# A change to a kernel

A Trainium2 kernel in raw Bass. Each change is traced through the code before it is run; then its result is given, and at the end why.

## The inputs

From the reference program:

~~~python
D_MODEL = 2048
BATCH = 1
SEQ = 256
DEPTH = 1
GRID_W = 64
N_META = 16
EPS = 1e-6
NEG_INF = -1e30
NA_HEADS = 8
NA_HEAD_DIM = 128
NA_WIN_ROWS = 8
NA_WIN_COLS = 16
NA_COL_BLOCK = 16
NA_KEY_COLS = NA_COL_BLOCK + NA_WIN_COLS
MLA_HEADS = 8
MLA_Q_RANK = 512
MLA_KV_RANK = 256
MLA_NOPE_DIM = 128
MLA_ROPE_DIM = 64
MLA_V_DIM = 128
MLA_QK_DIM = MLA_NOPE_DIM + MLA_ROPE_DIM
ROPE_THETA = 10000.0
Q_BLOCK = 128
D_FF = 5632
CONV_W = 3
NA_WIDTH = NA_HEADS * NA_HEAD_DIM
MLA_WIDTH = MLA_HEADS * MLA_V_DIM
D_MIX = NA_WIDTH + MLA_WIDTH
IN_COLS = 3 * NA_WIDTH + MLA_Q_RANK + MLA_KV_RANK + MLA_ROPE_DIM
IN_SPLITS = [NA_WIDTH, 2 * NA_WIDTH, 3 * NA_WIDTH, 3 * NA_WIDTH + MLA_Q_RANK, 3 * NA_WIDTH + MLA_Q_RANK + MLA_KV_RANK]
HEAD_DIM = 128
MOBA_HEADS = 8
MOBA_BLOCK = 256
MOBA_TOPK = 3
MOBA_Q_CHUNK = 32
SB_HEADS = 8
SB_Q_BLOCK = 128
POOL_WINDOWS = (2, 4, 8, 16)
POOL_GROUPS = len(POOL_WINDOWS)
POOL_GROUP = 256
POOL_WIDTH = POOL_GROUP * POOL_GROUPS
N_BRANCH = 3
def setup_inputs(seed=0):
    out = dict(first_inputs(seed))
    for name, value in second_inputs(seed + 1).items():
        if name != "x":
            out[name + "_2"] = value
    return out
def setup_inputs(seed=0):
    import zlib
    import numpy as np
    out = dict(_drawn_inputs(seed))
    spreads = {}
    factors = {'conv_b': 8.0,
     'norm_mix_2': 6.208,
     'norm_ffn_2': 17.829,
     'pool_scale_2': 8.0,
     'norm_final_2': 7.919,
     'rel_bias_2': 4.884}
    for name, (base, spread) in spreads.items():
        noise = np.random.default_rng([zlib.crc32(name.encode()), seed]).standard_normal(out[name].shape)
        drawn = base * np.exp(spread * noise) if base else spread * noise
        out[name] = __import__('jax').numpy.asarray(drawn.astype(out[name].dtype))
    for name, factor in factors.items():
        out[name] = (out[name] * factor).astype(out[name].dtype)
    return out
~~~

## The kernel

This version passes the check below. Parts that the changes do not touch are left out, as marked.

~~~python
from contextlib import ExitStack
import numpy as np
import concourse.bass as bass
from concourse import mybir
F32 = mybir.dt.float32
F32R = mybir.dt.float32r
ACT = mybir.ActivationFunctionType
ALU = mybir.AluOpType
AX_X = mybir.AxisListType.X
P = 128
D = 2048
DB = D // P
META = 16
SEQ = 256
L = META + SEQ
Q0 = META - 2
NQ = L - Q0
# ... lines 18 to 25 left out
FF = 5632
FFB = FF // P
# ... lines 28 to 31 left out
NA_WIDE = 216
ROPE = 64
# ... lines 34 to 39 left out
GC = 512
# ... lines 41 to 43 left out
SQ = 32
AHEAD = 2
CD = DB // 2
CF = FFB // 2
CH = HEADS // 2
CC = DB // 4
VEC_SIZES = dict(mix_g=DB, ffn_g=DB, conv_w=3 * FFB, conv_b=FFB, cq_g=CQB, ckv_g=CKVB, na_q_g=1,
                 na_k_g=1, q_nope_g=1, q_rope_g=1, k_nope_g=1, k_rope_g=1, out_g=DB, mix2_g=DB,
                 ffn2_g=DB, pool_scale=HEADS)
VEC = {name: sum(list(VEC_SIZES.values())[:i]) for i, name in enumerate(VEC_SIZES)}
NVEC = sum(VEC_SIZES.values())
# ... lines 55 to 57 left out
    def past(self, chunks, groups):
        return At(self.n + chunks, self.g + groups)
class Turn:
    def __init__(self, at, i, chunks, groups):
        assert chunks % RING == 0
        self.first, self.i, self.chunks, self.groups = at, i, chunks, groups
def chunks_behind(at, j=0):
    return at.n + j if isinstance(at, At) else at.i * at.chunks + (at.first.n + j)
def groups_behind(at, per, j=0):
    return at.g * per + j if isinstance(at, At) else at.i * (at.groups * per) + (at.first.g * per + j)
def shifted(at, chunks, groups):
    if isinstance(at, At):
        return at.past(chunks, groups)
    return Turn(at.first.past(chunks, groups), at.i, at.chunks, at.groups)
# ... lines 72 to 77 left out
def build(nc, hT, wts, vecs, ident, ones, tril, triu, cos_sin, na_bias, relT, onehot,
# ... lines 79 to 82 left out
    with ExitStack() as ctx:
        def sb(name, shape, dt=F32):
            return ctx.enter_context(nc.sbuf_tensor(name, shape, dt))
        def sem(name):
            return ctx.enter_context(nc.semaphore(name))
# ... lines 88 to 90 left out
        xs = sb("xs", [P, 2, DB, L], F32R)
        xh, xl = xs[:, 0], xs[:, 1]
# ... lines 93 to 95 left out
        vec = sb("vec", [P, NVEC])
        ident_s = sb("ident_s", [P, P])
        ones_s = sb("ones_s", [P, P])
        rstd = sb("rstd", [P, L])
        rs_a = sb("rs_a", [P, L])
        rs_b = sb("rs_b", [P, L])
        ss = sb("ss", [P, L])
        small = sb("small", [P, 4, 3])
        quads = sb("quads", [P, 2, 4, L])
        quad_a, quad_b = quads[:, 0], quads[:, 1]
        eps_s = sb("eps_s", [P, 1])
        roots = sb("roots", [P, 2])
# ... lines 108 to 110 left out
        def at(name, offset, shape, dt=F32):
            return nc.alloc_sbuf_tensor_at(name, shape, dt, offset=arena + offset)
# ... lines 113 to 160 left out
        bias = at("bias", 26112, [P, 3, NA_WIDE])
        bias2 = at("bias2", T0 + 4352, [P, 2, SEQ])
        acts = at("acts", 0, [P, 2, FFB, SEQ], F32R)
        acth, actl = acts[:, 0], acts[:, 1]
# ... lines 165 to 178 left out
        triu_s = sb("triu_s", [P, P])
        invc = sb("invc", [P, 4, META])
        ycs = at("ycs", 24576, [P, 2, HEADS, SEQ], F32R)
        ych, ycl = ycs[:, 0], ycs[:, 1]
# ... lines 183 to 189 stand in the diff
        mh, ml = ms[:, 0], ms[:, 1]
        def over_x(name, offset, shape):
            return nc.alloc_sbuf_tensor_at(name, shape, F32, offset=x_base + 4 * offset)
        y = over_x("y", 0, [P, 2, D])
        gain_row = over_x("gain_row", 2 * D, [P, D])
# ... lines 195 to 198 left out
        acc = ctx.enter_context(nc.psum_tensor("acc", [P, 4, 512], F32))
        aux = ctx.enter_context(nc.psum_tensor("aux", [P, 4, 512], F32))
        cos_s, sin_s, kpe, kpe_sq = (tab[:, k, :] for k in range(4))
        kpe_g = quad_b[0:ROPE, 3, :]
        raw_landed = [sem(f"raw_landed{s}") for s in range(RING)]
        hi_ready, lo_ready = sem("hi_ready"), sem("lo_ready")
        chunk_used = sem("chunk_used")
        block_done = sem("block_done")
        bank_free = sem("bank_free")
        group_out = sem("group_out")
        vec_landed, consts_landed, eps_ready = sem("vec_landed"), sem("consts_landed"), sem("eps_ready")
        h_half_landed = sem("h_half_landed")
        h_landed = [sem(f"h_landed{q}") for q in range(4)]
        warm_ready = sem("warm_ready")
        cq_scaled = sem("cq_scaled")
        xh_ready = sem("xh_ready")
        sq_ready, sq_used = sem("sq_ready"), sem("sq_used")
        x_ready = sem("x_ready")
        ss_ready, ss_sum, rs_ready = sem("ss_ready"), sem("ss_sum"), sem("rs_ready")
# ... lines 218 to 224 stand in the diff
        tables_landed = sem("tables_landed")
        pool_step, pool_ready = sem("pool_step"), sem("pool_ready")
        tri_ready = sem("tri_ready")
        roots_stored, roots_landed = sem("roots_stored"), sem("roots_landed")
        yb_hi, yb_ready = sem("yb_hi"), sem("yb_ready")
        m_sum, m_hi, m_ready = sem("m_sum"), sem("m_hi"), sem("m_ready")
        last_sum, last_turned = sem("last_sum"), sem("last_turned")
        row_landed, y_squared, y_times_g = sem("row_landed"), sem("y_squared"), sem("y_times_g")
        root_out, out_act, out_dve, stored = sem("root_out"), sem("out_act"), sem("out_dve"), sem("stored")
        STEPS = ("sqn", "sq", "sqa", "vc", "sums", "rs", "qk", "rt", "rh", "rl", "vtp", "vt", "scores", "sx", "exp", "p", "pt", "ptc", "ptd", "pv", "out", "done")
        S = {k: {s: sem(f"{k}_{s}") for s in STEPS} for k in ("na", "mla", "moba")}
        SB = {s: sem(f"sb_{s}") for s in ("copy", "z", "zs", "ln", "sp", "sh", "sl", "cum", "u", "exp", "a", "pv", "out", "done")}
# ... lines 237 to 257 left out
        MLA = Att("mla", QR, QT, L, KR, float(MLA_QK) ** -0.5, sx, pt, vt, osq, small, ss)
# ... lines 259 to 267 left out
        AT_OUTA = AT_OUTB.past(4 * CH, 4)
        AT_FFN = AT_OUTA.past(4 * CH, 4)
# ... lines 270 to 277 left out
        AT_FFN2 = AT_OUT2.past(4 * CD, 4)
        AT_DOWN2 = AT_FFN2.past(11 * 2 * CD, 22)
        AT_END = AT_DOWN2.past(4 * CF, 4)
        WIDE_FFN = 4
        WIDE_DOWN = WIDE_FFN + 11
        WIDE_IN2 = WIDE_DOWN + 4
# ... lines 284 to 291 stand in the diff
        NA_DMAS = 1
        MOBA_TURNS = ((0, 4, False), (4, 6, True), (6, HEADS, False))
        MOBA_LOADS = 2 * (P // COPIES) * 16
# ... lines 295 to 304 left out
        def in_turn(ap):
            return ap.rearrange("p (s a) -> p a s", s=2)
        def halves(ap):
            return ap.rearrange("p (s a) -> p s a", s=2)
        def bank(ob, n, rows=slice(0, P), first=0):
# ... lines 310 to 369 left out
        def _(pool):
# ... lines 371 to 408 left out
            for g, w in enumerate(WINDOWS):
                u = qkvu[:, 6 * HEADS + 2 * g:6 * HEADS + 2 * g + 2, :]
                src, step = u, 1
                while step < w:
# ... lines 413 to 415 left out
                    src, step = dst, 2 * step
# ... lines 417 to 427 left out
        def _(act):
# ... lines 429 to 437 left out
            def high_parts(at, count, first=0):
                for j in range(first, count):
                    high_part(at, j)
# ... lines 441 to 454 left out
            def exponentials(a, hd):
                act.wait_ge(a.s["sx"], hd + 1)
                src, scale = (aux, a.scale) if a is MLA else (a.sx, 1.0)
                for t in range(a.tiles):
                    n = a.spans[t]
                    last = act.activation(a.sx[0:a.rows, t, 0:n], src[0:a.rows, t, 0:n], ACT.Exp,
                                          bias=a.small[0:a.rows, 0, t:t + 1], scale=scale,
# ... lines 462 to 479 left out
            def outputs(a, hd, dst, gain):
                act.wait_ge(a.s["pv"], hd + 1)
                scale = vec[:, bass.ds(hd + gain, 1)]
# ... lines 483 to 496 left out
            def mla_rope_squares(hd):
                act.activation(sqr[:], flat(qrope[:, bass.ds(hd, 1), :]), ACT.Square)
                act.activation(qg[:], flat(qrope[:, bass.ds(hd, 1), :]), ACT.Copy,
                               scale=vec[0:ROPE, VEC["q_rope_g"]:VEC["q_rope_g"] + 1]).then_inc(MLA.s["sq"], 1)
# ... lines 501 to 542 left out
            def latent(at, k0, blocks, gain, c0):
                act.wait_ge(bank_free, groups_behind(at, 4, 4 + 4))
                for k in range(blocks):
                    act.activation(lath[:, k0 + k, c0:L], quad_a[:, k, c0:L], ACT.Copy,
                                   scale=vec[:, gain + k:gain + k + 1])
# ... lines 548 to 627 left out
            act.wait_ge(ss_sum, 3)
            act.activation(osq_na[:], aux[:, 3, Q0:L], ACT.Ln, scale=1.0 / (HEADS * P), bias=eps_s[:, 0:1])
            act.drain()
            act.activation(rs_a[:, 0:2], osq_na[:, 0:2], ACT.Exp, scale=-0.5)
            act.activation(by_column(rs_a[:, 2:NQ]), in_columns(osq_na[:, 2:NQ]), ACT.Exp, scale=-0.5).then_inc(rs_ready, 1)
            residual(AT_OUTA, 0, "ffn_g", slice(Q0, L), slice(Q0, L), CH, 1)
            with act.Fori(1, 4) as i:
                residual(Turn(AT_OUTA, i, CH, 1), i * 4, "ffn_g", slice(Q0, L), slice(Q0, L), CH, i + 1)
            def norm_in_first_group(at, k, done=0):
# ... lines 637 to 656 stand in the diff
                             slice(0, SEQ), CF, i * 2 + (WIDE_DOWN + k + 1))
            act.preload_act_table_set(LN_EXP)
            norm_in_first_group(AT_IN2, 5, 2)
            with act.Fori(1, 4) as i:
                high_parts(Turn(AT_IN2, i, CD, 1), CD)
            def values_by_token(at, dst):
                act.wait_ge(block_done, groups_behind(at, 3, 1))
                for t in range(2):
                    if t == 1:
                        act.wait_ge(chunk_used, chunks_behind(at, CD))
                    act.activation(dst[:, :, t * P:(t + 1) * P].rearrange("p (s e) d -> p s e d", e=2), token_values(t),
                                   ACT.Copy, scale=roots[:, t:t + 1]).then_inc(bank_free, 2)
# ... lines 669 to 673 left out
            act.wait_ge(group_out, WIDE_IN2S)
            def moba_head(at, i, by_token):
# ... lines 676 to 678 left out
                for j in range(CD):
# ... lines 680 to 684 left out
                    elif j == 5:
                        act.wait_ge(MOBA.s["pv"], i + 1)
                        act.activation(flat(yah[:, bass.ds(i, 1), :]), aux[:, 3, 0:SEQ], ACT.Copy).then_inc(MOBA.s["out"], 1)
                if by_token:
                    values_by_token(at, qkvu[:, bass.ds(i * 4 + 3 * HEADS, 4), :])
# ... lines 690 to 702 stand in the diff
            act.activation(ones_r[:], ones_s[:], ACT.Copy)
            act.activation(tril_r[:], tril_s[:], ACT.Copy).then_inc(tri_ready, 1)
            with act.Fori(0, 4) as i:
                at = Turn(AT_MERGEA, i, CD + CH, 2)
                for j in range(CD + CH):
# ... lines 708 to 714 left out
                    if step == 0:
                        act.wait_ge(SB["zs"], hd + 1)
                        act.activation(sbl[:], sbz[:], ACT.Abs)
                        act.drain()
                        act.activation(sbl[:], sbl[:], ACT.Exp, scale=-1.0)
                        act.drain()
                        act.activation(sbl[:], sbl[:], ACT.Ln, bias=1.0).then_inc(SB["ln"], 1)
                    elif j in (3, CD + 2):
                        act.wait_ge(SB["u"], hd + 1)
                        act.activation(sbl[:], sbz[:], ACT.Exp).then_inc(SB["exp"], 1)
                    elif step == 5:
                        act.wait_ge(SB["pv"], hd + 1)
                        act.activation(flat(ych[:, bass.ds(hd, 1), :]), aux[:, 3, 0:SEQ], ACT.Copy).then_inc(SB["out"], 1)
# ... lines 728 to 746 left out
            for g in range(2):
                high_part(AT_MERGEB, g)
                act.wait_ge(chunk_used, AT_POOL.n + g + 1)
# ... lines 750 to 755 left out
            with act.Fori(0, 3) as i:
# ... lines 757 to 759 left out
                act.activation(mh[:, bass.ds(i * 4, 4), :], turned[:], ACT.Copy).then_inc(m_hi, 1)
# ... lines 761 to 763 left out
            for b in range(2):
                last = act.activation(mh[:, 12 + 2 * b:14 + 2 * b, :].rearrange("p e n -> p (e n)"), aux[:, b, 0:2 * SEQ], ACT.Copy)
            last.then_inc(m_hi, 1)
            residual(AT_OUT2, 0, "ffn2_g", slice(META, L), slice(0, SEQ), CD, WIDE_OUT2 + 1, 3)
            with act.Fori(1, 4) as i:
# ... lines 769 to 775 stand in the diff
                return act.activation(y_sq[:, t, :], y[:, t, k * GC:(k + 1) * GC], ACT.Square, accum_out=sq_sums[:, t, k:k + 1])
            for k in range(4):
                at = AT_DOWN2.past(k * CF, k)
                if k:
                    high_parts(at, 3)
# ... lines 781 to 787 stand in the diff
                    act.wait_ge(y_times_g, 3)
                act.drain()
                act.activation(y_root[:, t:t + 1], sq_sums[:, t, 3:4], ACT.Ln, scale=1.0 / D, bias=sums_3[:, t:t + 1])
                act.drain()
                act.activation(y_root[:, t:t + 1], y_root[:, t:t + 1], ACT.Exp, scale=-0.5).then_inc(root_out, 1)
                act.drain()
                for k in range(2):
                    yk = y[:, t, k * GC:(k + 1) * GC]
                    act.activation(yk, yk, ACT.Copy, scale=y_root[:, t:t + 1]).then_inc(out_act, 1)
        @block.vector
        def _(dve):
            def low_part(at, j):
                j += AHEAD
                dve.wait_ge(hi_ready, chunks_behind(at, j + 1))
                if is_rope_keys(at, j):
                    dve.tensor_tensor(kpe_w[:, :, ROPE:2 * ROPE], rope_keys(slot_of(at, j)),
                                      kpe_w[:, :, 0:ROPE].bitcast(F32), ALU.subtract).then_inc(lo_ready, 1)
                    return
                dve.tensor_tensor(wlo[:, slot_of(at, j), :], raw[:, slot_of(at, j), :],
                                  whi[:, slot_of(at, j), :].bitcast(F32), ALU.subtract).then_inc(lo_ready, 1)
            def low_parts(at, count, first=0):
                for j in range(first, count):
                    low_part(at, j)
            def wait_block(at, chunks, ob):
                if ob < 3:
                    dve.wait_ge(block_done, groups_behind(at, 3, ob + 1))
                else:
                    dve.wait_ge(chunk_used, chunks_behind(at, chunks))
            def times_rms(at, chunks, dst, cols, scale=None):
                scale = rstd if scale is None else scale
                n = cols.stop - cols.start
                for ob in range(4):
                    wait_block(at, chunks, ob)
                    dve.tensor_tensor(halves(dst(ob)), bank(ob, n), halves(scale[:, cols]), ALU.mult)\
                        .then_inc(bank_free, 1)
            def sum_parts(at, chunks, dst, ahead=None):
                for ob in range(4):
                    wait_block(at, chunks, ob)
                    dve.tensor_reduce(halves(flat(dst[:, ob:ob + 1, :])), both_parts(ob), AX_X, ALU.add)\
                        .then_inc(bank_free, 1)
                if ahead:
                    low_part(*ahead)
                dve.drain()
            def sums_times_rms(at, chunks, dst, ahead=None, root=0):
                sum_parts(at, chunks, dst, ahead)
                if root:
                    dve.wait_ge(rs_ready, root)
                dve.tensor_tensor(dst, dst, rstd[:, META:L].unsqueeze(1).to_broadcast([P, 4, SEQ]), ALU.mult)\
                    .then_inc(group_out, 1)
# ... lines 837 to 841 left out
            def residual(at, b0, chunks, gain, cols, dst_cols, xh0, sq0, scale=None, done=2):
                low_parts(at, chunks, done)
                n = cols.stop - cols.start
                following = shifted(at, chunks, 1)
# ... lines 846 to 896 left out
            def outputs(a, hd, hi, lo, gain):
                dve.wait_ge(a.s["out"], hd + 1)
                scale = vec[:, bass.ds(hd + gain, 1)]
# ... lines 900 to 907 left out
                dve.tensor_tensor(a.ss[:, Q0:L], a.ss[:, Q0:L], a.osq[:], ALU.add).then_inc(a.s["done"], 1)
# ... lines 909 to 960 left out
                dve.sem_inc(a.s["done"], 1)
# ... lines 962 to 1043 left out
            for j in range(6 * CD):
                hd, step = j // 6, j % 6
                na = hd - 4
                def evict_group():
                    if j % CD == CD - 1:
                        half, part = divmod(j // CD, 3)
                        c0 = 0 if part else Q0
# ... lines 1051 to 1108 left out
            for hd in range(4, HEADS):
                at = AT_OUTB.past((hd - 4) * CH, hd - 4)
                if hd == 4:
                    outputs(MLA, HEADS - 1, mixbh, mixbl, VEC["out_g"] + HEADS)
                    dve.drain()
                    dve.sem_inc(ss_ready, 1)
# ... lines 1115 to 1126 left out
                if hd == 4:
                    dve.wait_ge(rs_ready, 2)
                    dve.memset(ss[:], 0.0)
                dve.drain()
                for ob in range(4):
                    wait_block(at, CH, ob)
                    dve.tensor_tensor(halves(oq[:, ob, :]), bank(ob, NQ), halves(rs_b[:, 0:NQ]), ALU.mult).then_inc(bank_free, 1)
            outputs(NA, HEADS - 1, mixah, mixal, VEC["out_g"])
            add_to_h(HEADS - 1)
            dve.drain()
            dve.sem_inc(ss_ready, 1)
            low_parts(AT_OUTA, 2)
            dve.wait_ge(rs_ready, 3)
            residual(AT_OUTA, 0, CH, "ffn_g", slice(Q0, L), slice(Q0, L), lambda b: DB + b, 5, rs_a)
            with dve.Fori(1, 4) as i:
# ... lines 1142 to 1194 stand in the diff
                             slice(META, L), slice(0, SEQ), lambda b: i * 8 + (2 * DB + 4 * k + b), i * 2 + (9 + k))
            low_parts(AT_IN2, CD, 2)
            sums_times_rms(AT_IN2, CD, qkvu[:, 0:4, :], None, 5)
            dve.memset(ss[:], 0.0)
            with dve.Fori(1, 4) as i:
# ... lines 1200 to 1204 left out
            def moba_head(at, i, by_token):
                for j in range(CD):
# ... lines 1207 to 1211 left out
                    elif j == 5:
                        dve.wait_ge(MOBA.s["out"], i + 1)
                        dve.tensor_tensor(flat(yal[:, bass.ds(i, 1), :]), aux[:, 3, 0:SEQ],
                                          flat(yah[:, bass.ds(i, 1), :]).bitcast(F32), ALU.subtract)\
                            .then_inc(MOBA.s["done"], 1)
# ... lines 1217 to 1268 left out
            def turn_over(first, last):
                for n in range(first, last):
                    a, c = n // 4 * SQ, n % 4
                    rows = slice(c * SQ, (c + 1) * SQ)
                    done = dve.transpose(turned[rows].rearrange("p e (t n) -> p t e n", t=2)[:, :, :, a:a + SQ],
                                         gated[a:a + SQ].rearrange("p t (e c k) -> p t e c k", e=4, k=SQ)[:, :, :, c, :])
                return done
# ... lines 1276 to 1299 left out
            with dve.Fori(0, 3) as i:
                at = Turn(AT_MERGEB.past(CD + CH, 2), i, CD + CH, 2)
                dve.drain()
# ... lines 1303 to 1309 left out
                dve.tensor_tensor(ml[:, bass.ds(i * 4, 4), :], turned[:], mh[:, bass.ds(i * 4, 4), :].bitcast(F32),
                                  ALU.subtract).then_inc(m_ready, 1)
# ... lines 1312 to 1316 left out
            for b in range(2):
                last = dve.tensor_tensor(ml[:, 12 + 2 * b:14 + 2 * b, :].rearrange("p e n -> p (e n)"), aux[:, b, 0:2 * SEQ],
                                         mh[:, 12 + 2 * b:14 + 2 * b, :].rearrange("p e n -> p (e n)").bitcast(F32), ALU.subtract)
            last.then_inc(m_ready, 1)
            residual(AT_OUT2, 0, CD, "ffn2_g", slice(META, L), slice(0, SEQ), lambda b: 3 * DB + b, 13, done=3)
# ... lines 1322 to 1328 stand in the diff
                              h[c:c + SQ, 4 * k:4 * k + 4, META:L].rearrange("p e (t a i) -> p t e a i", t=2, i=SQ)[:, :, :, a, :])
            def add_product(k, t):
                at = AT_DOWN2.past(k * CF, k)
                if t == 0:
                    dve.wait_ge(block_done, groups_behind(at, 3, 1))
                else:
                    dve.wait_ge(chunk_used, chunks_behind(at, CF))
                yk = halves(y[:, t, k * GC:(k + 1) * GC])
                dve.tensor_tensor(yk, in_order(acc[:, 2 * t + k % 2, 0:GC]), yk, ALU.add).then_inc(bank_free, 2)
            def times_g(k):
                dve.wait_ge(y_squared, k + 1)
                yk = y[:, :, k * GC:(k + 1) * GC]
# ... lines 1341 to 1349 stand in the diff
                        if k == 1:
                            dve.wait_ge(row_landed, 16)
# ... lines 1352 to 1359 stand in the diff
            for t in range(2):
                add_product(3, t)
                dve.wait_ge(root_out, t + 1)
# ... lines 1363 to 1367 left out
        def _(pe):
            def wide_chunk(at, j, chunks, x, x_hi, halfway=None):
                slot = slot_of(at, j)
                pe.wait_ge(lo_ready, chunks_behind(at, j + 1))
                for ob in range(4):
                    if halfway and ob == 2:
                        halfway()
                    if j == 0:
                        pe.wait_ge(bank_free, groups_behind(at, 4, ob + 1))
# ... lines 1377 to 1386 left out
                        else:
                            low()
                            last = high(False, True)
# ... lines 1390 to 1396 stand in the diff
                    if halfway and t == 1:
# ... lines 1398 to 1405 stand in the diff
                        kt = 2 * j + k
                        hi, lo = (weights_in_turn(w[:, slot, k * GC:(k + 1) * GC]) for w in (whi, wlo))
                        pe.matmul(dst, x[:, 0, kt, cols], hi, start=kt == 0, stop=False)
                        pe.matmul(dst, x[:, 1, kt, cols], hi, start=False, stop=False)
                        last = pe.matmul(dst, x[:, 0, kt, cols], lo, start=False, stop=kt == 2 * chunks - 1)
                    if j == chunks - 1 and t == 0:
                        last.then_inc(block_done, 3)
                last.then_inc(chunk_used, 1)
            def chunk(at, j, chunks, x_hi, x_lo, n, blocks=4, width=P, row=GC, per_chunk=2, halfway=None):
                slot = slot_of(at, j)
                pe.wait_ge(lo_ready, chunks_behind(at, j + 1))
                for ob in range(blocks):
                    if halfway and ob == 2:
                        halfway()
                    if j == 0:
                        pe.wait_ge(bank_free, groups_behind(at, 4, ob + 1))
# ... lines 1422 to 1429 left out
                    if j == chunks - 1 and ob < blocks - 1:
                        last.then_inc(block_done, 1 if ob < blocks - 2 else 5 - blocks)
                last.then_inc(chunk_used, 1)
            def group(at, chunks, *args, waits={}, **kwargs):
                for j in range(chunks):
                    if j in waits:
                        pe.wait_ge(*waits[j])
                    (wide_chunk if len(args) == 2 else chunk)(at, j, chunks, *args, **kwargs)
# ... lines 1438 to 1440 left out
            def norm_in_first_group(at, xs, x0):
                for j in range(CD):
                    if j % 2 == 0:
                        pe.wait_ge(x_ready, x0 + j // 2 + 1)
                    (wide_chunk if len(xs) == 2 else chunk)(at, j, CD, *xs)
                    if j == CD - 3:
                        token_sums(x_ready, x0 + 4)
# ... lines 1448 to 1454 left out
            def weigh_values(a, hd):
# ... lines 1456 to 1458 left out
                if a is NA:
                    def product(kt, q0, q1, start, stop):
# ... lines 1461 to 1477 left out
            def both(t, first=0):
                cols = slice(first, first + SEQ)
                return (lambda kt: t[:, :, kt, cols].rearrange("p k (s a) -> p k a s", s=2),
                        lambda kt: in_turn(t[:, 0, kt, cols]))
# ... lines 1482 to 1564 left out
            for j in range(6 * CD):
# ... lines 1566 to 1591 left out
                elif step == 5:
                    if na >= 0:
                        pe.wait_ge(NA.s["done"], na + 2)
# ... lines 1595 to 1597 left out
            for hd in range(4, HEADS):
# ... lines 1599 to 1603 left out
                for j in range(CH):
                    chunk(at, j, CH, xq(mixbh), xq(mixbl), NQ, halfway=finish_head if j == 3 else None)
                    if j == 0:
                        na_scores(hd)
                        pe.wait_ge(MLA.s["done"], HEADS + 1)
                    elif j == 1 and hd == 4:
                        token_sums(ss_ready, 1)
                    elif j == 2:
                        pe.wait_ge(rs_ready, 2)
                        na_values(hd)
                        transpose_probabilities(NA, hd)
            for j in range(CH):
                pe.wait_ge(NA.s["done"], 2 * j + 3)
                if j == 2:
                    token_sums(ss_ready, 2, ss_na)
# ... lines 1619 to 1638 stand in the diff
                group(Turn(AT_IN2, i, CD, 1), CD, *both(xs))
            for g in range(4, 6):
                for j in range(CD):
                    token_chunk(AT_IN2.past(g * CD, g), j, CD, xs)
            def moba_head(at, i, by_token):
                for j in range(CD):
# ... lines 1645 to 1648 left out
                    if j == 0:
                        pe.wait_ge(MOBA.s["qk"], i + 1)
                        pe.wait_ge(MOBA.s["done"], i + 1)
# ... lines 1652 to 1662 left out
            pe.wait_ge(MOBA.s["done"], HEADS + 1)
            pe.wait_ge(bank_free, 4 * AT_MERGEA.g + 2)
# ... lines 1665 to 1703 left out
            for g in range(2):
# ... lines 1705 to 1715 left out
                last.then_inc(chunk_used, 1)
            merge(AT_MERGEB, ybs, (yb_ready, 2))
            for j in range(CD):
                if j == 2:
                    pe.wait_ge(last_sum, 3)
                    for e in range(4):
                        for t in range(2):
                            last = pe.transpose(aux[:, e // 2, e % 2 * SEQ + t * P:e % 2 * SEQ + (t + 1) * P],
                                                gated[:, t, e * P:(e + 1) * P], ident_s[:])
                    last.then_inc(last_turned, 1)
                if j % 2 == 0:
                    pe.wait_ge(m_ready, j // 2 + 1)
# ... lines 1728 to 1734 stand in the diff
                cols = slice(t * P, (t + 1) * P)
                for n in range(2):
                    kt = 2 * j + n
                    hi, lo = (weights_in_turn(w[:, slot, n * GC:(n + 1) * GC]) for w in (whi, wlo))
                    pe.matmul(dst, acth[:, kt, cols], hi, start=kt == 0, stop=False)
                    pe.matmul(dst, actl[:, kt, cols], hi, start=False, stop=False)
                    last = pe.matmul(dst, acth[:, kt, cols], lo, start=False, stop=kt == 2 * CF - 1)
                if j == CF - 1 and t == 0:
                    last.then_inc(block_done, 3)
                elif t == 1:
                    last.then_inc(chunk_used, 1)
            for k in range(4):
                at = AT_DOWN2.past(k * CF, k)
                together = CF if k < 3 else CF - RING
                for j in range(together):
                    if k == 0 and j in (0, CF - 2):
                        pe.wait_ge(act_ready, 21 + (j > 0))
# ... lines 1752 to 1758 stand in the diff
                        pe.wait_ge(lo_ready, at.n + j + 1)
                        down_tile(at, k, j, t)
def _blocks(a, n):
    return np.ascontiguousarray(np.asarray(a).reshape(n, P).T)
def _chunks(w, c0, c1, rows=2, width=GC):
# ... lines 1764 to 1768 left out
def _rows_by_column(w):
    m = np.arange(GC)
    return w.reshape(-1, GC, w.shape[1])[:, m % 2 * (GC // 2) + m // 2].reshape(w.shape)
def _layout(inputs):
    f = {k: np.asarray(v) for k, v in inputs.items()}
    one = {k: f[k][0] for k in ("w_in", "w_q_up", "w_kv_up", "w_out", "w_gate", "w_up", "w_down", "w_in_2", "w_pool_2",
                                "w_br_a_2", "w_br_b_2", "w_br_c_2", "w_out_2", "w_gate_2", "w_up_2", "w_down_2")}
    stream = []
    def groups(w, lo=0, hi=None):
        for c in range(lo, w.shape[1] if hi is None else hi, GC):
            stream.append(_chunks(w, c, c + GC))
# ... lines 1780 to 1809 left out
    for b, name in ((2, "w_br_c_2"), (1, "w_br_b_2")):
        if b == 1:
            stream.append(wp.transpose(0, 3, 1, 2, 4).reshape(2, P, CE))
        for c in range(0, D, GC):
            groups(w2, gates + b * D + c, gates + b * D + c + GC)
            groups(one[name], c, c + GC)
    groups(_rows_by_column(one["w_out_2"]))
# ... lines 1817 to 1823 stand in the diff
        c = np.zeros((P, 1), np.float32)
        c[:n, 0] = a
        return c
    cols = dict(
        mix_g=_blocks(f["mix_norm_g"], DB), ffn_g=_blocks(f["ffn_norm_g"], DB),
        conv_w=_blocks(f["conv_w"], 3 * FFB), conv_b=_blocks(f["conv_b"], FFB),
# ... lines 1830 to 1877 left out
def kernel(**inputs):
# ... lines 1879 to 1883 left out
    for name in _ARGS:
        a = np.ascontiguousarray(given[name])
        arrays[f"in_{name}"] = a
        args.append(nc.dram_tensor(f"in_{name}", a.shape, F32, kind="ExternalInput").ap())
# ... lines 1888 to 1892 left out
~~~

## The check

Each version is built for the chip and then run in the instruction-level simulator with its race detector on. The run must end, and the outputs must be finite and agree with the reference within bounds. A version can fail by a data race, a semaphore race, a deadlock, NaN or inf, wrong values, a read of memory that it has not written, or a refusal by the build. The simulator fills memory that was never written with NaN and refuses most reads of bytes that still belong to an earlier tile. The race detector takes semaphore waits and drains, with what follows from them, as order. Queue order serves between TensorE's matmuls and transposes, except in the row-tile case below; on another engine it does not order a compute instruction's write after an earlier compute instruction's read, whatever the distance. It also counts as data races, when nothing orders them, two engines on one PSUM bank and 32-partition quadrant, reads included; two matmuls from different row tiles of one tiling mode into one bank and quadrant; and two Pool instructions in which different Q7 cores both read or both write the same 16 partitions, the cores being counted from each operand's start partition. A wait on an engine's compute instruction covers its earlier compute instructions. Most reads of SBUF or PSUM bytes last written under another tensor's name are refused, padding included.

## Change 1, to the kernel above

~~~diff
--- before.py
+++ after.py
@@ -183,7 +183,7 @@
         ybs = at("ybs", 40960, [P, 2, HEADS, SEQ], F32R)
         ybh, ybl = ybs[:, 0], ybs[:, 1]
         msum = at("msum", T0, [P, 4, 2, GC])
-        turned = at("turned", 0, [P, 4, SEQ])
+        turned = at("turned", 90496, [P, 4, SEQ])
         gate_s = spare[:, 0:2 * GC].rearrange("p (t c) -> p t c", t=2)
         gated = spare[:, 4 * L:4 * L + 2 * GC].rearrange("p (t c) -> p t c", t=2)
         ms = at("ms", T0 - 4 * DB * SEQ, [P, 2, DB, SEQ], F32R)
@@ -218,7 +218,7 @@
         lat_hi, lat_ready, lat_sum, lat_rs = sem("lat_hi"), sem("lat_ready"), sem("lat_sum"), sem("lat_rs")
         lat_added = sem("lat_added")
         silu_in, silu_out = sem("silu_in"), sem("silu_out")
-        act_hi, act_ready = sem("act_hi"), sem("act_ready")
+        act_hi, act_ready, act_turned = sem("act_hi"), sem("act_ready"), sem("act_turned")
         bias_landed, bias_free = sem("bias_landed"), sem("bias_free")
         dist_landed, dist_sum, dist_ready, dist_stored = (
             sem("dist_landed"), sem("dist_sum"), sem("dist_ready"), sem("dist_stored"))
@@ -284,8 +284,6 @@
         WIDE_IN2S = WIDE_IN2 + 4
         WIDE_MERGEA = WIDE_IN2S + 6
         WIDE_OUT2 = WIDE_MERGEA
-        WIDE_FFN2 = WIDE_OUT2 + 4
-        WIDE_DOWN2 = WIDE_FFN2 + 22
         assert nc.sbuf_base <= arena
         assert AT_END.n + RING == NCH
         NCONST = 3 * 16
@@ -637,20 +635,18 @@
                 high_parts(at, CD - 1, done)
                 inv_rms(rstd[:], aux[:, 3, 0:L], D, ss_sum, k, rs_ready)
                 high_part(at, CD - 1)
-            def ffn(start, turn0, k, before_silu, done, wide):
-                def turn(at, i, first):
-                    norm_in_first_group(at, k, first) if first else high_parts(at, CD, 2)
-                    high_parts(shifted(at, CD, 1), before_silu)
-                    act.wait_ge(silu_in, i + (turn0 + 1))
-                    act.activation(quad_b[:, :, 0:SEQ], quad_b[:, :, 0:SEQ], ACT.Silu).then_inc(silu_out, 1)
-                    high_parts(shifted(at, CD, 1), CD, before_silu)
-                    high_parts(shifted(at, 2 * CD, 2), 2)
-                    act.wait_ge(group_out, wide(i))
-                    act.activation(acth[:, bass.ds(i * 4, 4), :], quad_a[:, :, 0:SEQ], ACT.Copy).then_inc(act_hi, 1)
-                turn(start, 0, done)
-                with act.Fori(1, 11) as i:
-                    turn(Turn(start, i, 2 * CD, 2), i, 0)
-            ffn(AT_FFN, 0, 4, 3, 2, lambda i: i + (WIDE_FFN + 1))
+            def ffn_turn(at, i, first):
+                norm_in_first_group(at, 4, 2) if first else high_parts(at, CD, 2)
+                high_parts(shifted(at, CD, 1), 3)
+                act.wait_ge(silu_in, i + 1)
+                act.activation(quad_b[:, :, 0:SEQ], quad_b[:, :, 0:SEQ], ACT.Silu).then_inc(silu_out, 1)
+                high_parts(shifted(at, CD, 1), CD, 3)
+                high_parts(shifted(at, 2 * CD, 2), 2)
+                act.wait_ge(group_out, i + (WIDE_FFN + 1))
+                act.activation(acth[:, bass.ds(i * 4, 4), :], quad_a[:, :, 0:SEQ], ACT.Copy).then_inc(act_hi, 1)
+            ffn_turn(AT_FFN, 0, True)
+            with act.Fori(1, 11) as i:
+                ffn_turn(Turn(AT_FFN, i, 2 * CD, 2), i, False)
             with act.Fori(0, 2) as i:
                 for k in range(2):
                     residual(shifted(Turn(AT_DOWN, i, 2 * CF, 2), k * CF, k), i * 8 + 4 * k, "mix2_g", slice(META, L),
@@ -690,13 +686,13 @@
             for first, last, by_token in MOBA_TURNS:
                 with act.Fori(first, last) as i:
                     moba_head(Turn(AT_IN2S, i, CD, 1), i, by_token)
-            def gates_by_token(at):
+            def gates_by_token(at, func=ACT.Sigmoid):
                 act.wait_ge(bank_free, groups_behind(at, 4, 4))
                 act.wait_ge(block_done, groups_behind(at, 3, 1))
                 for t in range(2):
                     if t == 1:
                         act.wait_ge(chunk_used, chunks_behind(at, CD))
-                    act.activation(gate_s[:, t, :], acc[:, t, 0:GC], ACT.Sigmoid, scale=roots[:, t:t + 1])\
+                    act.activation(gate_s[:, t, :], acc[:, t, 0:GC], func, scale=roots[:, t:t + 1])\
                         .then_inc(bank_free, 2)
             act.wait_ge(MOBA.s["done"], HEADS + 1)
             act.wait_ge(tables_landed, 48)
@@ -769,7 +765,27 @@
                 residual(Turn(AT_OUT2, i, CD, 1), i * 4, "ffn2_g", slice(META, L), slice(0, SEQ), CD,
                          i + (WIDE_OUT2 + 1))
             act.preload_act_table_set(LN_EXP)
-            ffn(AT_FFN2, 11, 6, 1, 2, lambda i: i * 2 + (WIDE_FFN2 + 2))
+            def ffn2_rest(at):
+                gates_by_token(at, ACT.Silu)
+                high_parts(shifted(at, CD, 1), CD, 2)
+                high_parts(shifted(at, 2 * CD, 2), 2)
+            def turned_high(i):
+                act.wait_ge(act_turned, i + 1)
+                act.activation(acth[:, bass.ds(i * 4, 4), :], turned[:], ACT.Copy).then_inc(act_hi, 1)
+            high_parts(AT_FFN2, CD, 2)
+            act.wait_ge(ss_sum, 6)
+            act.activation(roots[:], aux[:, 2:4, 0:1].rearrange("p b o -> p (b o)"), ACT.Ln, scale=1.0 / D, bias=eps_s[:, 0:1])
+            act.drain()
+            act.activation(roots[:], roots[:], ACT.Exp, scale=-0.5)
+            act.drain()
+            high_parts(AT_FFN2.past(CD, 1), 2)
+            ffn2_rest(AT_FFN2)
+            with act.Fori(0, 10) as i:
+                at = Turn(AT_FFN2.past(2 * CD, 2), i, 2 * CD, 2)
+                high_parts(at, CD, 2)
+                turned_high(i)
+                high_parts(shifted(at, CD, 1), 2)
+                ffn2_rest(at)
             act.preload_act_table_set(LN_EXP)
             def square_sums(t, k):
                 act.wait_ge(bank_free, 4 + 4 * (AT_DOWN2.g + k) + 2 * (t + 1))
@@ -781,7 +797,10 @@
                     for t in range(2):
                         last = square_sums(t, k - 1)
                     last.then_inc(y_squared, 1)
-                high_parts(at, CF if k < 3 else CF - AHEAD, 3 if k else 2)
+                if k == 0:
+                    high_parts(at, CD, 2)
+                    turned_high(10)
+                high_parts(at, CF if k < 3 else CF - AHEAD, 3 if k else CD)
             for t in range(2):
                 square_sums(t, 3)
                 if t == 0:
@@ -1142,53 +1161,43 @@
                 residual(Turn(AT_OUTA, i, CH, 1), i * 4, CH, "ffn_g", slice(Q0, L), slice(Q0, L),
                          lambda b: i * 4 + (DB + b), i + 5, rs_a)
             dve.memset(quad_a[:, :, NQ:NQ + 1], 0.0)
-            def ffn(start, turn0, k, conv, done):
-                c0 = Q0 if conv else META
-                nt = L - c0
-                def turn(at, i, done=2):
-                    low_parts(at, CD, done)
-                    if conv:
-                        dve.wait_ge(rs_ready, k)
-                        times_rms(at, CD, lambda ob: quad_a[:, ob, 0:nt], slice(c0, L))
-                    else:
-                        sums_times_rms(at, CD, quad_b[:, :, 0:SEQ], (shifted(at, CD, 1), 0), k)
-                    dve.drain()
-                    if conv:
-                        for tap in range(3):
-                            low_part(shifted(at, CD, 1), tap)
-                            if tap:
-                                dve.drain()
-                            for ob in range(4):
-                                w = vec[:, bass.ds(i * 4 + (VEC["conv_w"] + tap * FFB + ob), 1)]
-                                src = quad_a[:, ob, 1 + tap:1 + tap + SEQ]
-                                if tap == 0:
-                                    last = dve.tensor_scalar(quad_b[:, ob, 0:SEQ], src, w,
-                                                             vec[:, bass.ds(i * 4 + (VEC["conv_b"] + ob), 1)],
-                                                             ALU.mult, ALU.add)
-                                else:
-                                    last = dve.scalar_tensor_tensor(quad_b[:, ob, 0:SEQ], src, w, quad_b[:, ob, 0:SEQ],
-                                                                    ALU.mult, ALU.add)
-                        last.then_inc(silu_in, 1)
-                    else:
-                        dve.sem_inc(silu_in, 1)
-                    at = shifted(at, CD, 1)
-                    low_parts(at, CD - 2, 3 if conv else 1)
-                    dve.wait_ge(silu_out, i + (turn0 + 1))
-                    dve.tensor_tensor(quad_b[:, :, 0:SEQ], quad_b[:, :, 0:SEQ],
-                                      rstd[:, META:L].unsqueeze(1).to_broadcast([P, 4, SEQ]), ALU.mult)
-                    low_parts(at, CD, CD - 2)
-                    product, following = quad_a[:, :, 0:SEQ], shifted(at, CD, 1)
-                    sum_parts(at, CD, product, (following, 0))
-                    dve.tensor_tensor(product, product, quad_b[:, :, 0:SEQ], ALU.mult).then_inc(group_out, 1)
-                    low_part(following, 1)
-                    dve.wait_ge(act_hi, i + (turn0 + 1))
-                    dve.tensor_tensor(actl[:, bass.ds(i * 4, 4), :], quad_a[:, :, 0:SEQ],
-                                      acth[:, bass.ds(i * 4, 4), :].bitcast(F32), ALU.subtract).then_inc(act_ready, 1)
-                turn(start, 0, done)
-                with dve.Fori(1, 11) as i:
-                    turn(Turn(start, i, 2 * CD, 2), i)
-                dve.memset(ss[:], 0.0)
-            ffn(AT_FFN, 0, 4, True, 2)
+            def ffn_turn(at, i):
+                low_parts(at, CD, 2)
+                dve.wait_ge(rs_ready, 4)
+                times_rms(at, CD, lambda ob: quad_a[:, ob, 0:NQ], slice(Q0, L))
+                dve.drain()
+                for tap in range(3):
+                    low_part(shifted(at, CD, 1), tap)
+                    if tap:
+                        dve.drain()
+                    for ob in range(4):
+                        w = vec[:, bass.ds(i * 4 + (VEC["conv_w"] + tap * FFB + ob), 1)]
+                        src = quad_a[:, ob, 1 + tap:1 + tap + SEQ]
+                        if tap == 0:
+                            last = dve.tensor_scalar(quad_b[:, ob, 0:SEQ], src, w,
+                                                     vec[:, bass.ds(i * 4 + (VEC["conv_b"] + ob), 1)],
+                                                     ALU.mult, ALU.add)
+                        else:
+                            last = dve.scalar_tensor_tensor(quad_b[:, ob, 0:SEQ], src, w, quad_b[:, ob, 0:SEQ],
+                                                            ALU.mult, ALU.add)
+                last.then_inc(silu_in, 1)
+                at = shifted(at, CD, 1)
+                low_parts(at, CD - 2, 3)
+                dve.wait_ge(silu_out, i + 1)
+                dve.tensor_tensor(quad_b[:, :, 0:SEQ], quad_b[:, :, 0:SEQ],
+                                  rstd[:, META:L].unsqueeze(1).to_broadcast([P, 4, SEQ]), ALU.mult)
+                low_parts(at, CD, CD - 2)
+                product, following = quad_a[:, :, 0:SEQ], shifted(at, CD, 1)
+                sum_parts(at, CD, product, (following, 0))
+                dve.tensor_tensor(product, product, quad_b[:, :, 0:SEQ], ALU.mult).then_inc(group_out, 1)
+                low_part(following, 1)
+                dve.wait_ge(act_hi, i + 1)
+                dve.tensor_tensor(actl[:, bass.ds(i * 4, 4), :], quad_a[:, :, 0:SEQ],
+                                  acth[:, bass.ds(i * 4, 4), :].bitcast(F32), ALU.subtract).then_inc(act_ready, 1)
+            ffn_turn(AT_FFN, 0)
+            with dve.Fori(1, 11) as i:
+                ffn_turn(Turn(AT_FFN, i, 2 * CD, 2), i)
+            dve.memset(ss[:], 0.0)
             with dve.Fori(0, 2) as i:
                 for k in range(2):
                     residual(shifted(Turn(AT_DOWN, i, 2 * CF, 2), k * CF, k), i * 8 + 4 * k, CF, "mix2_g",
@@ -1322,7 +1331,37 @@
             with dve.Fori(1, 4) as i:
                 residual(Turn(AT_OUT2, i, CD, 1), i * 4, CD, "ffn2_g", slice(META, L), slice(0, SEQ),
                          lambda b: i * 4 + (3 * DB + b), i + 13)
-            ffn(AT_FFN2, 11, 6, False, 2)
+            def products_by_token(at):
+                up, following = shifted(at, CD, 1), shifted(at, 2 * CD, 2)
+                low_parts(up, CD)
+                low_part(following, 0)
+                for t in range(2):
+                    if t == 0:
+                        dve.wait_ge(block_done, groups_behind(up, 3, 1))
+                    else:
+                        dve.wait_ge(chunk_used, chunks_behind(up, CD))
+                    dve.wait_ge(bank_free, groups_behind(at, 4, 4 + 2 * (t + 1)))
+                    dve.scalar_tensor_tensor(gated[:, t, :], acc[:, 2 + t, 0:GC], roots[:, t:t + 1], gate_s[:, t, :],
+                                             ALU.mult, ALU.mult).then_inc(bank_free, 2)
+                low_part(following, 1)
+                dve.drain()
+            def turned_parts(at, i):
+                for k in range(4):
+                    turn_over(4 * k, 4 * k + 3)
+                    low_part(at, 2 + k)
+                    last = turn_over(4 * k + 3, 4 * k + 4)
+                last.then_inc(act_turned, 1)
+                low_parts(at, CD, 6)
+                dve.wait_ge(act_hi, i + 12)
+                dve.tensor_tensor(actl[:, bass.ds(i * 4, 4), :], turned[:], acth[:, bass.ds(i * 4, 4), :].bitcast(F32),
+                                  ALU.subtract).then_inc(act_ready, 1)
+            low_parts(AT_FFN2, CD, 2)
+            products_by_token(AT_FFN2)
+            with dve.Fori(0, 10) as i:
+                at = Turn(AT_FFN2.past(2 * CD, 2), i, 2 * CD, 2)
+                turned_parts(at, i)
+                products_by_token(at)
+            turned_parts(AT_DOWN2, 10)
             def turn_h(k, n):
                 a, c = n // 4, n % 4 * SQ
                 dve.transpose(y[a * SQ:(a + 1) * SQ, :, k * GC:(k + 1) * GC].rearrange("p t (e f) -> p t e f", e=4)[:, :, :, c:c + SQ],
@@ -1341,9 +1380,11 @@
                 return dve.tensor_tensor(yk, yk, gain_row[:, k * GC:(k + 1) * GC].unsqueeze(1).to_broadcast([P, 2, GC]), ALU.mult)
             for k in range(4):
                 at = AT_DOWN2.past(k * CF, k)
-                for j in range(0 if k else 2, CF if k < 3 else CF - AHEAD):
-                    low_part(at, j)
+                for j in range(0 if k else 6, CF if k < 3 else CF - AHEAD):
+                    if k or j >= CD:
+                        low_part(at, j)
                     if k and j == 0:
+                        dve.drain()
                         for t in range(2):
                             add_product(k - 1, t)
                     if k and j == 19:
@@ -1352,8 +1393,9 @@
                         last = times_g(k - 1)
                         if k < 3:
                             last.then_inc(y_times_g, 1)
-                    if 3 <= j < 19:
-                        turn_h(k, j - 3)
+                    first = 3 if k else 6
+                    if first <= j < first + 16:
+                        turn_h(k, j - first)
             dve.tensor_reduce(sums_3[:], sq_sums[:, :, 0:3], AX_X, ALU.add)
             dve.drain()
             dve.tensor_scalar(sums_3[:], sums_3[:], 1.0 / D, EPS, ALU.mult, ALU.add).then_inc(y_times_g, 1)
@@ -1390,7 +1432,7 @@
                     if j == chunks - 1 and ob < 3:
                         last.then_inc(block_done, 1)
                 last.then_inc(chunk_used, 1)
-            def token_chunk(at, j, chunks, x, pair=None, halfway=None):
+            def token_chunk(at, j, chunks, x, pair=None, halfway=None, early=False):
                 slot = slot_of(at, j)
                 pe.wait_ge(lo_ready, chunks_behind(at, j + 1))
                 for t in range(2):
@@ -1398,8 +1440,8 @@
                         halfway()
                     if j == 0 and pair is None:
                         pe.wait_ge(bank_free, groups_behind(at, 4, token_bank(t) + 1))
-                    elif j == 0 and t == 0:
-                        pe.wait_ge(bank_free, groups_behind(at, 4))
+                    elif j == 0 and (early or t == 0):
+                        pe.wait_ge(bank_free, groups_behind(at, 4, t + 1 if early else 0))
                     dst = acc[:, token_bank(t) if pair is None else 2 * pair + t, 0:GC]
                     cols = slice(t * P, (t + 1) * P)
                     for k in range(2):
@@ -1619,20 +1661,17 @@
                 chunk(AT_OUTA, j, CH, xq(mixah), xq(mixal), NQ)
             with pe.Fori(1, 4) as i:
                 group(Turn(AT_OUTA, i, CH, 1), CH, xq(mixah), xq(mixal), NQ)
-            def ffn(start, c0, c1, n, x0):
-                def turn(at, first):
-                    gate = both(xs, c0) if n == SEQ else (
-                        lambda kt: in_turn(xh[:, kt, c0:c0 + n]), lambda kt: in_turn(xl[:, kt, c0:c0 + n]), n)
-                    norm_in_first_group(at, gate, x0) if first else group(at, CD, *gate)
-                    group(shifted(at, CD, 1), CD, *both(xs, c1))
-                turn(start, True)
-                with pe.Fori(1, 11) as i:
-                    turn(Turn(start, i, 2 * CD, 2), False)
+            def ffn_turn(at, first):
+                gate = (lambda kt: in_turn(xh[:, kt, Q0:L]), lambda kt: in_turn(xl[:, kt, Q0:L]), NQ)
+                norm_in_first_group(at, gate, 8) if first else group(at, CD, *gate)
+                group(shifted(at, CD, 1), CD, *both(xs, META))
             def down(start, a0):
                 for k in range(4):
                     group(start.past(k * CF, k), CF, *both(acts),
                           waits={0: (act_ready, a0 + 10), CF - 2: (act_ready, a0 + 11)} if k == 0 else {})
-            ffn(AT_FFN, Q0, META, NQ, 8)
+            ffn_turn(AT_FFN, True)
+            with pe.Fori(1, 11) as i:
+                ffn_turn(Turn(AT_FFN, i, 2 * CD, 2), False)
             down(AT_DOWN, 0)
             norm_in_first_group(AT_IN2, both(xs), 12)
             with pe.Fori(1, 4) as i:
@@ -1728,7 +1767,23 @@
                 wide_chunk(AT_OUT2, j, CD, *both(ms))
             for i in range(1, 4):
                 group(AT_OUT2.past(i * CD, i), CD, *both(ms))
-            ffn(AT_FFN2, 0, 0, SEQ, 16)
+            for j in range(CD):
+                if j % 2 == 0:
+                    pe.wait_ge(x_ready, 16 + j // 2 + 1)
+                token_chunk(AT_FFN2, j, CD, xs, 0, early=True)
+                if j == CD - 2:
+                    for t in range(2):
+                        last = pe.matmul(aux[:, 2 + t, 0:1], ss[:, META + t * P:META + (t + 1) * P], ones_s[:, 0:1],
+                                         start=True, stop=True)
+                    last.then_inc(ss_sum, 1)
+            for j in range(CD):
+                token_chunk(AT_FFN2.past(CD, 1), j, CD, xs, 1)
+            with pe.Fori(1, 11) as i:
+                at = Turn(AT_FFN2, i, 2 * CD, 2)
+                for j in range(CD):
+                    token_chunk(at, j, CD, xs, 0)
+                for j in range(CD):
+                    token_chunk(shifted(at, CD, 1), j, CD, xs, 1)
             def down_tile(at, k, j, t):
                 slot = slot_of(at, j)
                 dst = acc[:, 2 * t + k % 2, 0:GC]
@@ -1752,7 +1807,7 @@
                     pe.wait_ge(lo_ready, at.n + j + 1)
                     for t in range(2):
                         if j == 0:
-                            pe.wait_ge(bank_free, 4 * at.g + (2 * t + 1 if k == 0 else 0))
+                            pe.wait_ge(bank_free, 4 * at.g + (2 * t if k == 0 else 0))
                         down_tile(at, k, j, t)
                 for t in range(2):
                     for j in range(together, CF):
@@ -1817,7 +1872,7 @@
     for c in range(0, FF, GC):
         groups(one["w_gate_2"], c, c + GC)
         groups(one["w_up_2"], c, c + GC)
-    groups(one["w_down_2"])
+    groups(_rows_by_column(one["w_down_2"]))
     stream.append(np.zeros((RING, P, CE), np.float32))
     wts = np.concatenate(stream)
     def column(a, n=P):
~~~

### Trace

1. Inventory, in diff order.
- `turned` moves from arena 0 to 90496 (4096 B).
- New semaphore `act_turned`. `WIDE_FFN2` and `WIDE_DOWN2` go.
- ACT: `ffn` becomes `ffn_turn` for the first FFN; `gates_by_token` takes a function; new second FFN with `roots`, `turned_high`, `ffn2_rest`; DOWN2 high parts are split around `turned_high(10)`.
- DVE: `ffn_turn`; `products_by_token`, `turned_parts`; DOWN2 low parts from 8, `turn_h` from j=6 for k=0, an added drain.
- PE: `early` in `token_chunk`; FFN2 by token in acc banks 0,1 and 2,3; sums into aux banks 2,3; DOWN2 waits `2 * t`.
- Host: `w_down_2` rows permuted.

2. First FFN. With turn0=0, k=4, before_silu=3, conv on: `silu_in` ≥ i+1, `group_out` ≥ i+WIDE_FFN+1, `rs_ready` ≥ 4, `act_hi` ≥ i+1, x0=8, and `dve.memset(ss[:], 0.0)` stays after the loop. Identical to before.

3. Place of `turned`. `acts` covers 2·44·256·4 = 90112 B, so 90496..94592 clears it. This matters, because `turned` now lives together with `acts`. `msum` is 16384 B from T0, and `ms` runs from T0−16384 to T0+16384. T0 is in omitted lines; 90496−16384 = 74112 would put `ms` at 57728, just above the end of `ybs` at 57344, a tidy fit. Whether arena+94592 fits SBUF cannot be formed from the printed lines. It stays a residual risk.

4. Counting `bank_free` before a group g: all banks free means 4g+4 (`wait_ge(bank_free, groups_behind(at, 4, ob + 1))`, and `square_sums` agrees). First gate group, early: t=0 waits 4g+1 for bank 0, t=1 waits 4g+2 for bank 1, matching OUT2's evictions of one each. The first up group, pair 1, waits 4(g+1) = 4g+4: all OUT2 banks evicted.

5. Middle trip, gate g, up g+1. ACT waits 4g+4, evicts banks 0 and 1, leaving 4g+6 then 4g+8. DVE waits 4g+6 and 4g+8 and adds 2 after each. Can DVE's own first +2 meet its second wait while ACT's second eviction is pending? DVE first runs `low_parts(up, CD)`, whose chunks up+4 to up+9 need `hi_ready` from `high_parts(shifted(at, CD, 1), CD, 2)`, issued after both gate activations. A wait on an engine's compute instruction covers its earlier compute instructions, so 4g+8 already stands before DVE's first product. The same order makes PE's next gate wait 4(g+2)=4g+8 mean "both gates evicted", and the next up wait 4g+12 means "both products taken". No ambiguous increment.

6. `block_done` and `chunk_used`: `token_chunk` adds 3 at the last chunk's t=0 and 1 to `chunk_used` at t=1. ACT waits 3g+1, DVE 3(g+1)+1, then the full chunk count for t=1. Both banks are complete when read, and no two engines share a bank.

7. Statistics. PE waits `x_ready` 17, 18, 19, 20 at j=0,2,4,6; the old `token_sums` needed 20 too, so `ss` is complete after j=6. Each sum is lhsT `ss[:, META+tP:...]` [128,128] with `ones_s[:,0:1]`, giving [128 tokens,1]. Separate banks 2 and 3, each with start. `ss_sum` 6 is the old count. ACT forms Ln, drain, Exp, drain. Old reads of `roots` are ordered through `bank_free`, PE's `x_ready` wait and `ss_sum`. DVE reads `roots` only after ACT's gate increments. `rs_ready` 6 loses both its increment and its printed waiter; omitted waiters cannot be judged.

8. `gate_s`: ACT rewrites it only at `bank_free` ≥ 4g+4, which includes DVE's two reads. The first overwrite of that space follows `ss_sum`, hence the residual's end.

9. `gated` and `turned`. Is DVE's rewrite of `gated` ordered after its own transposes? The last transpose increments `act_turned`; ACT copies and increments `act_hi`; DVE waits `i + 12`. Closed. Transposes read `gated` after `dve.drain()` in `products_by_token`. The next write of `turned` follows ACT's read by `act_hi` and DVE's own subtraction by that same drain. The sixteen 32×32 positions across four e and two t fill all 4096 B.

10. Counts: first FFN leaves `act_hi` = 11. i=0 gives 12, i=9 gives 21, the final i=10 gives 22; `act_ready` likewise. PE wants 21 at j=0, kt below 40, and 22 at j=20, kt 40..43. The 11 products fill act indices 0..43.

11. Possible cycle? In trip i ACT does high parts at+4..at+9, then waits for the transposes. DVE meanwhile does low parts at+4..at+7 between transposes, enough for PE to use at+5, which frees the slot for at+9 (ring of 4 inferred). ACT then supplies `act_hi`; DVE's low parts 6 and 7 already have their high parts. Following chunks 2 and 3 need up chunks 6 and 7 used, and those do not depend on DVE's eviction. No cycle. For DOWN2, ACT does 2..7, turns, then 8 onward; DVE does 2..7 in `turned_parts`, and `if k or j >= CD` resumes at 8. No chunk is skipped or doubled.

12. DOWN2 banks, group G: both gates evicted gives 4G, up t=0 gives 4G+2. Tile t=0 writes bank 0 after 4G; t=1 writes bank 2 after 4G+2. k=1 writes banks 1 and 3 after 4G+4, which includes bank 3's eviction. k=2 at 4G+8 follows both first `add_product` calls.

13. `turn_h` for k=0 covers j=6..21, n=0..15. `y` overlays `xs`, but DVE's last product waited for every FFN2 chunk. The new drain orders these transposes before `add_product(0, t)`. The load of `gain_row` is omitted.

14. Values. PSUM column m holds weight column m%2·256+m//2 if `weights_in_turn` is the interleave that `_rows_by_column` serves for `w_out_2` along the same `turn_over` path. Rows of `w_down_2` get that permutation in 11 blocks of 512. Gate and up share one order; silu(root·gate)·root·up is the same formula. Token columns t·128+n match `down_tile`. The product takes one PSUM tensor input, within the Trainium skill's VectorE rule in "PSUM — Partial Sum Buffer".

15. Weighing: no fault follows from the printed lines. The riskiest new access is DVE's second product with its self-incremented `bank_free`; the `hi_ready` wait inside `low_parts(up, CD)` closes it. What remains is space and neighbours at arena 90496. A pass is expected.

Verdict before the run: it passes the check (chance of passing: 80 in 100).

### Result

The version passed the check. It also gave the right result on a Trainium2 chip.

## Why change 1 passed

A near version failed with a data race:

~~~text
RaceCondition: Single-core race (core 0)
READ(y_109) without proper synchronization with prior op WRITE(y_109) which is DVE instruction #2217, but this READ is only synchronized with DVE instructions through #2216.
Prior Instruction I-6601 : DVE StreamTranspose out=[dt.float32@y_109_set+393248:[[4096, 32], [2048, 2], [128, 4], [1, 32]]] in=[dt.float32@h_set+139376:[[4352, 32], [128, 2], [272, 4], [1, 32]]] 
Current Instruction I-6611 : DVE TensorTensor out=[dt.float32@y_109_set:[[4096, 128], [1, 512]]] in=[dt.float32@acc_set:[[2048, 128], [1, 2], [2, 256]], dt.float32@y_109_set:[[4096, 128], [1, 512]]] op=AluOpType.add  update:S[bank_free]+=2
~~~

From that version to this one:

~~~diff
--- before.py
+++ after.py
@@ -1385,4 +1385,5 @@
                         low_part(at, j)
                     if k and j == 0:
+                        dve.drain()
                         for t in range(2):
                             add_product(k - 1, t)
~~~

The easiest place to break was the move of `turn_h` for `k == 0` from j=3..18 to j=6..21 (`first = 3 if k else 6`). `add_product(0, 0)` waits on `block_done`, which PE raises at j=21 of the first down group. PE reaches it after the `lo_ready` of `low_part(at, 19)`, since `low_part` works `AHEAD` = 2 chunks further on. Under the check's rule that a wait on an engine's compute instruction covers its earlier compute instructions, that covers every compute instruction DVE issued up to that low part. The old range issued its last transpose at j=18, before it. The new range issues n=13, 14 and 15 at j=19, 20 and 21, after it, and the later low parts wait only on ACT.

The message shows exactly this. The write offset is 393248 = 96·4096 + 32, so a=3, c=32, n=13, and the read of `y_109` at offset 0 is `add_product(0, 0)`. Synchronisation reaches #2216, and the write is #2217. The one differing line, `dve.drain()` before the two products, orders all sixteen transposes. For k=1 and 2 the range still ends at j=18.

The trace in hindsight. The forecast was right. Step 13 decided the place that the near version breaks: "The new drain orders these transposes before `add_product(0, t)`". It gave the range j=6..21 correctly but did not work out that the old range was covered by `low_part(at, 19)` and that n=13 to 15 no longer are. Step 15 named `bank_free` as the riskiest place instead; that too is closed, as step 5 shows. Step 3 rested on a guessed T0 of 74112 and an unseen arena limit, step 11 on an inferred ring of 4, and step 14 on the omitted `weights_in_turn`. The result settles the doubts over space, over a waiter on `rs_ready` 6, over the load of `gain_row`, and over the row permutation.

To carry over. When a change moves an engine's writes later in a loop, recount which of its own instructions another engine's semaphore chain covers before the same engine reads those bytes; the last few may fall behind the covered one and need a wait or an explicit drain.
